# A change to a kernel

A Trainium2 kernel in raw Bass. Each change is traced through the code before it is run; then its result is given, and at the end why.

## The inputs

From the reference program:

~~~python
D_MODEL = 1024
BATCH = 1
SEQ = 256
DEPTH = 2
DEC_BATCH = 8
DEC_SEQ = 4
PAST_LEN = 2048
PAGE_SIZE = 128
N_A_LAYERS = DEPTH // 2
N_B_LAYERS = DEPTH - N_A_LAYERS
N_DENSE = (DEPTH + 1) // 2
N_MOE = DEPTH // 2
CONV_CH = D_MODEL
CONV_W = 31
HEAD_DIM = 64
N_HEADS = D_MODEL // HEAD_DIM
N_KV_HEADS = 4
GROUP = N_HEADS // N_KV_HEADS
WINDOW = 128
BLOCK = WINDOW
NUM_BUCKETS = 32
MAX_DISTANCE = 128
D_FF = 2816
N_EXPERTS = 8
TOP_K = 2
D_FF_EXPERT = 3584
EPS = 1e-6
kernel_name = 'yoco_conformer_swa_sink_moe_step'
_drawn_inputs = setup_inputs
def setup_inputs(seed: int = 0) -> dict:
    key = jax.random.key(seed)
    ks = iter(jax.random.split(key, 40))
    def nrm(shape, scale):
        return jax.random.normal(next(ks), shape, jnp.float32) * scale
    def gain(shape):
        return 1.0 + nrm(shape, 0.02)
    HD = N_HEADS * HEAD_DIM
    return {
        'x_prompt': nrm((BATCH, SEQ, D_MODEL), 1.0),
        'x_sample': nrm((DEC_BATCH, DEC_SEQ, D_MODEL), 1.0),
        'state_conv': nrm((N_A_LAYERS, DEC_BATCH, CONV_W - 1, CONV_CH), 0.5),
        'cache_k_win': nrm((DEC_BATCH, WINDOW, N_KV_HEADS, HEAD_DIM), 1.0),
        'cache_v_win': nrm((DEC_BATCH, WINDOW, N_KV_HEADS, HEAD_DIM), 1.0),
        'g_conv_norm': gain((N_A_LAYERS, D_MODEL)),
        'w_pw1': nrm((N_A_LAYERS, D_MODEL, 2 * CONV_CH), D_MODEL ** -0.5),
        'b_pw1': nrm((N_A_LAYERS, 2 * CONV_CH), 0.02),
        'w_dw': nrm((N_A_LAYERS, CONV_W, CONV_CH), CONV_W ** -0.5),
        'b_dw': nrm((N_A_LAYERS, CONV_CH), 0.02),
        'g_ln': gain((N_A_LAYERS, CONV_CH)),
        'b_ln': nrm((N_A_LAYERS, CONV_CH), 0.02),
        'w_pw2': nrm((N_A_LAYERS, CONV_CH, D_MODEL), CONV_CH ** -0.5),
        'b_pw2': nrm((N_A_LAYERS, D_MODEL), 0.02),
        'g_kv_norm': gain((D_MODEL,)),
        'w_kv': nrm((D_MODEL, 2 * N_KV_HEADS * HEAD_DIM), D_MODEL ** -0.5),
        'g_k_norm': gain((HEAD_DIM,)),
        'g_attn_norm': gain((N_B_LAYERS, D_MODEL)),
        'w_q': nrm((N_B_LAYERS, D_MODEL, HD), D_MODEL ** -0.5),
        'g_q_norm': gain((N_B_LAYERS, HEAD_DIM)),
        'sinks': nrm((N_B_LAYERS, N_HEADS), 1.0),
        'w_o': nrm((N_B_LAYERS, HD, D_MODEL), HD ** -0.5),
        'rel_bias': nrm((NUM_BUCKETS, N_HEADS), 0.5),
        'g_ffn_norm': gain((N_DENSE, D_MODEL)),
        'w_gate': nrm((N_DENSE, D_MODEL, D_FF), D_MODEL ** -0.5),
        'w_up': nrm((N_DENSE, D_MODEL, D_FF), D_MODEL ** -0.5),
        'w_down': nrm((N_DENSE, D_FF, D_MODEL), D_FF ** -0.5),
        'g_moe_norm': gain((N_MOE, D_MODEL)),
        'w_router': nrm((N_MOE, D_MODEL, N_EXPERTS), D_MODEL ** -0.5),
        'w_e_gate': nrm((N_MOE, N_EXPERTS, D_MODEL, D_FF_EXPERT), D_MODEL ** -0.5),
        'w_e_up': nrm((N_MOE, N_EXPERTS, D_MODEL, D_FF_EXPERT), D_MODEL ** -0.5),
        'w_e_down': nrm((N_MOE, N_EXPERTS, D_FF_EXPERT, D_MODEL), D_FF_EXPERT ** -0.5),
    }
def setup_inputs(seed=0):
    import zlib
    import numpy as np
    out = dict(_drawn_inputs(seed))
    spreads = {}
    factors = {'g_kv_norm': 8.09,
     'g_attn_norm': 27.073,
     'g_q_norm': 35.761,
     'sinks': 18.446,
     'g_ffn_norm': 3.633,
     'b_ln': 2.754,
     'g_moe_norm': 8.0}
    for name, (base, spread) in spreads.items():
        noise = np.random.default_rng([zlib.crc32(name.encode()), seed]).standard_normal(out[name].shape)
        drawn = base * np.exp(spread * noise) if base else spread * noise
        out[name] = __import__('jax').numpy.asarray(drawn.astype(out[name].dtype))
    for name, factor in factors.items():
        out[name] = (out[name] * factor).astype(out[name].dtype)
    return out
~~~

## The kernel

This version passes the check below. Parts that the changes do not touch are left out, as marked.

~~~python
from contextlib import ExitStack
import numpy as np
import concourse.bass as bass
from concourse import mybir
F32 = mybir.dt.float32
F32R = mybir.dt.float32r
I32 = mybir.dt.int32
ALU = mybir.AluOpType
ACT = mybir.ActivationFunctionType
AX = mybir.AxisListType
P = 128
D = 1024
KT_D = D // P
SEQ, NB, DS = 256, 8, 4
NS = NB * DS
T = SEQ + NS
TT = [(0, 128), (128, 128), (256, NS)]
CW = 31
HD, NH, NKV, GR = 64, 16, 4, 4
WIN = 128
FF, FE, NE, TOP_K = 2816, 3584, 8, 2
FT = FF // P
FH = FT // 2
EPS = 1e-6
MASKED = -1e30
UNIT = 2048
BPU = UNIT // P
CH = 256
NCH = FE // CH
UPE = 3 * NCH
LAND, RING = 6, 4
RAW = 4
SLOTS = 128
PASSES = -(-T // SLOTS)
GATES_AT = KT_D + 2
NOT_HERE = 4096.0
PE_CONV = 3
POOL_CONV = 1
DVE_CONV = KT_D - PE_CONV
TAPS_BETWEEN = 6
TAPS = 8
GROUPS = [range(a, min(a + TAPS, CW)) for a in range(0, CW, TAPS)]
DOWN_UNITS = -(-KT_D * FH // BPU)
U_PW1 = 0
U_PW2 = U_PW1 + KT_D
U_GU = [U_PW2 + KT_D // 2, 0]
U_DOWN = [U_GU[0] + FH, 0]
U_GU[1] = U_DOWN[0] + DOWN_UNITS
U_DOWN[1] = U_GU[1] + FH
U_K = U_DOWN[1] + DOWN_UNITS
U_V = U_K + 1
U_Q = U_V + 1
U_O = U_Q + KT_D // 2
DENSE = U_O + KT_D // 2
DOWN_LAST = KT_D * FH - BPU * (DOWN_UNITS - 1)
VEC = {}
# ... lines 57 to 62 left out
NVEC = _at
CON = {}
# ... lines 65 to 69 left out
NCON = _at
NREL = 33
RLEN = 384
def build(nc, io):
    with ExitStack() as ctx:
        def sb(name, shape, dt=F32, stack=ctx):
            return stack.enter_context(nc.sbuf_tensor(name, shape, dt))
        def sem(name):
            return ctx.enter_context(nc.semaphore(name))
        bank = [ctx.enter_context(nc.psum_tensor(f"bank{i}", [P, 512], F32)) for i in range(8)]
        STAT, MEAN = bank[7], bank[6]
# ... lines 81 to 83 left out
        X = sb("X", [P, KT_D, T])
# ... lines 85 to 93 left out
        def phase(*tensors):
            phases[0] += 1
            with ExitStack() as stack:
                return [sb(f"{n}_{phases[0]}", s, dt, stack) for n, s, dt in tensors]
# ... lines 98 to 117 left out
        QZ = raw_flat[:, 0:16 * 64].rearrange("p (n b r) -> p n b r", n=2, b=NB)
# ... lines 119 to 122 left out
        pTn = stats[:].rearrange("p a t -> p (a t)")[0:NS, 0:512]
        moe = [("d_hi0", [P, UNIT], F32R), ("d_hi1", [P, UNIT], F32R),
               ("d_lo0", [P, UNIT], F32R), ("d_lo1", [P, UNIT], F32R),
               ("H_tok", [P, 3, D], F32), ("pick", [P, 3, SLOTS], F32), ("PG", [P, 3, SLOTS], F32),
               ("PT", [SLOTS, T], F32), ("slot_of", [P, 3, PASSES * NE + 1], F32),
               ("gate_of", [P, 3, PASSES * NE + 1], F32), ("lg", [P, 6, 3, NE], F32), ("rt", [P, 3], F32),
               ("cmp", [P, 2, 3, NE, NE], F32), ("top", [P, 16], F32), ("trips", [1, 2], I32)]
        (d_hi0, d_hi1, d_lo0, d_lo1, H_tok, pick, PG, PT, slot_of, gate_of, lg, rt, cmp_, top, trips,
         xe_hi, xe_lo, silu_g, he, heT_hi, heT_lo, oe) = phase(
            *moe, ("xe_hi", [P, D], F32R), ("xe_lo", [P, D], F32R), ("silu_g", [P, CH], F32),
            ("he", [SLOTS, CH], F32), ("heT_hi", [P, CH], F32R), ("heT_lo", [P, CH], F32R),
            ("oe", [SLOTS, D], F32))
        Hm = phase(*moe, ("Hm", [P, KT_D, T], F32))[-1]
        d_hi, d_lo = [d_hi0, d_hi1], [d_lo0, d_lo1]
        def v(name, k=0, n=1):
            a = VEC[name][0] + k
            return vec[:, a:a + n]
        def c(name):
            return con[:, CON[name][0]:CON[name][1]]
        ident = c("ident")
# ... lines 143 to 149 left out
        d_used = sem("d_used")
# ... lines 151 to 180 left out
        hm_ready, lg_done, lg_ready, htok_done, htok_ready, ex_ready, sel_ready, pos_done, route_ready = (
            sem(n) for n in ("hm_ready", "lg_done", "lg_ready", "htok_done", "htok_ready", "ex_ready",
                             "sel_ready", "pos_done", "route_ready"))
        PG_ready = sem("PG_ready")
        P_ready, gathered, xe_hi_ready, xe_ready, PT_done, PT_ready = (
            sem(n) for n in ("P_ready", "gathered", "xe_hi_ready", "xe_ready", "PT_done", "PT_ready"))
        esilu_ready, he_ready, heT_done, heT_hi_ready, heT_ready = (
            sem(n) for n in ("esilu_ready", "he_ready", "heT_done", "heT_hi_ready", "heT_ready"))
        oe_ready, y_done, y_added = (
            sem(n) for n in ("oe_ready", "y_done", "y_added"))
        stored, conv_stored, kv_stored = sem("stored"), sem("conv_stored"), sem("kv_stored")
        STEPS = [(0, 0), (0, 1), (1, 0), (1, 1), None, (2, 0), (2, 1), (3, 0), (3, 1)]
        TURNS = [0]
# ... lines 194 to 196 left out
        OUT_STEPS = [i for i, _step in enumerate(STEPS) if _step is None or _step[0] % 2 == 1]
        FIRST_UNITS = [(0, 0), (0, 1), (1, 0), (1, 1)]
        def sample_out(rows, ng, i):
            return bank[6][rows, 256 * ng:256 * ng + 256].rearrange("p (b i g t) -> p i g b t", b=NB, i=2, g=GR)[:, i]
        def sample_rows(dst, rows, ng):
            return dst[rows, GR * ng:GR * ng + GR, SEQ:T].rearrange("p g (b t) -> p g b t", b=NB)
        def h_number(a, k):
            return KT_D * a + k if a < 3 else 3 * KT_D + 2 * k + (a - 3)
        def toeplitz(head, n_heads, rows, first, cols):
            per_head = P * RLEN
            return bass.AP(tensor=io["rel_rows"].tensor, offset=head * per_head + first,
                           ap=[[RLEN - 1, rows], [per_head, n_heads], [1, cols]])
        block = ctx.enter_context(nc.Block())
        @block.sync
        def _(sp):
            for i in range(4):
                sp.dma_start(X[:, 2 * i:2 * i + 2, :], io["x"][:, 2 * i:2 * i + 2, :]).then_inc(in_x[i], 16)
            for n in range(DENSE):
                if n >= LAND:
                    sp.wait_ge(split, n - LAND + 1)
                cols = UNIT
                if n in (U_DOWN[0] + DOWN_UNITS - 1, U_DOWN[1] + DOWN_UNITS - 1):
                    cols = DOWN_LAST * P
                sp.dma_start(land[n % LAND][:, 0:cols], io["w_dense"][n, :, 0:cols]).then_inc(landed[n % LAND], 16)
            def expert_pass(first_trip):
                with sp.Fori(0, NE) as e:
                    trip = sp.snap(first_trip + e)
                    for u in range(UPE):
                        ch, j = divmod(u, 3)
                        if u < LAND:
                            sp.wait_ge(split, DENSE - LAND + 1 + u)
                        if j < 2:
                            sp.wait_ge(split, trip * (2 * NCH) + (DENSE + 2 * (ch - 2) + j + 1))
                        else:
                            sp.wait_ge(d_split, trip * NCH + (ch + 1))
                        slot = (DENSE + u) % LAND
                        sp.dma_start(land[slot][:], io["w_expert"][bass.ds(e, 1), u, :, :].rearrange(
                            "a p n -> (a p) n")).then_inc(landed[slot], 16)
            expert_pass(0)
            sp.wait_ge(route_ready, 1)
            passes = sp.value_load(trips[0:1, 0:1], min_val=1, max_val=PASSES)
            with sp.If(passes > 1):
                with sp.Fori(1, passes) as p:
                    expert_pass(p * NE)
            n_trips = sp.value_load(trips[0:1, 1:2], min_val=NE, max_val=PASSES * NE)
            for half in range(2):
                sp.wait_ge(y_added, n_trips * KT_D + 4 * (half + 1))
                sp.dma_start(io["y"][:, 4 * half:4 * half + 4, :], X[:, 4 * half:4 * half + 4, :]).then_inc(stored, 16)
            sp.wait_ge(stored, 32)
            sp.wait_ge(conv_stored, 32)
            sp.wait_ge(kv_stored, 80)
        @block.tensor
        def _(pe):
            def mm3(out, w, x, start, stop):
                pe.matmul(out, w[0], x[0], start=start, stop=False)
                pe.matmul(out, w[0], x[1], start=False, stop=False)
                return pe.matmul(out, w[1], x[0], start=False, stop=stop)
            def wblock(n, i):
                a, b = i * P, (i + 1) * P
                return w_hi[n % RING][:, a:b], w_lo[n % RING][:, a:b]
            def H(k, a=0, b=T):
                return H_hi[:, k, a:b], H_lo[:, k, a:b]
            def G(k):
                return G_hi[:, k, :], G_lo[:, k, :]
            def wait_h(a, k):
                m = h_number(a, k)
                pe.wait_ge(h_ready[m % 2], m // 2 + 1)
            def mean_part(q, k):
                pe.wait_ge(sq_ready, KT_D * q + k + 1)
                pe.matmul(STAT[:, 0:T], c("mean_d"), sq[:, k % 2, :], start=(k == 0),
                          stop=(k == KT_D - 1)).then_inc(sq_summed, 1)
# ... lines 268 to 373 left out
            def head_mean(i):
                pe.wait_ge(kq_sq, i + 1)
                if i >= 2:
                    pe.wait_ge(kq_sd, i - 1)
                pe.matmul(bank[4 + i % 2][:, 0:T], c("mean_head"), sq[:, i % 2, :], start=True,
                          stop=True).then_inc(kq_ms, 1)
# ... lines 380 to 491 left out
            def route_sums(k):
                pe.wait_ge(sq_ready, KT_D * 4 + k + 1)
                pe.wait_ge(hm_ready, k + 1)
                if k == 0:
                    pe.wait_ge(PT_ready, 1)
                    pe.matmul(STAT[:, 0:32], ident, PT[:, 0:32], start=True, stop=False)
                for i, (t0, nt) in enumerate(TT):
                    last = pe.matmul(STAT[0:nt, i:i + 1], sq[:, k % 2, t0:t0 + nt], c("mean_d")[:, 0:1],
                                     start=False, stop=False)
                last.then_inc(sq_summed, 1)
                for i, (t0, nt) in enumerate(TT):
                    last = pe.matmul(STAT[0:nt, 8 + NE * i:8 + NE * i + NE], Hm[:, k, t0:t0 + nt], router[:, k, :],
                                     start=False, stop=False)
                if k == KT_D - 1:
                    pe.matmul(STAT[:, 0:32], ident, PT[:, 0:32], start=False, stop=True).then_inc(lg_done, 1)
            def to_tokens(k):
                if k >= 4:
                    pe.wait_ge(htok_ready, 3)
                for i, (t0, nt) in enumerate(TT):
                    last = pe.transpose(bank[4 + i][0:nt, P * (k % 4):P * (k % 4) + P], Hm[:, k, t0:t0 + nt], ident)
                if k % 4 == 3:
                    last.then_inc(htok_done, 1)
# ... lines 514 to 542 left out
                m = TT[j][1]
                last = pe.matmul(STAT[:, 64:64 + NE], c("ones")[0:m, :], sel[0:m, j, :], start=(j == 0), stop=(j == 2))
            last.then_inc(pos_done, 1)
            def gather(h):
                for k in range(4):
                    for j, (t0, nt) in enumerate(TT):
                        last = pe.matmul(bank[4 + h][:, P * k:P * k + P],
                                         H_tok[0:nt, j, (4 * h + k) * P:(4 * h + k + 1) * P],
                                         pick[0:nt, j, :], start=(j == 0), stop=(j == 2))
                last.then_inc(gathered, 1)
            def turn_gates():
                for j, (t0, nt) in enumerate(TT):
                    last = pe.transpose(bank[7][:, t0:t0 + nt], PG[0:nt, j, :], ident[0:nt, 0:nt])
                last.then_inc(PT_done, 1)
            pe.wait_ge(htok_ready, 6)
            pe.wait_ge(P_ready, 1)
            gather(0)
            gather(1)
            pe.wait_ge(route_ready, 1)
            n_trips = pe.value_load(trips[0:1, 1:2], min_val=NE, max_val=PASSES * NE)
            def back(trip, k, out=bank[7], banks=1):
                pe.wait_ge(oe_ready, trip * 2 + 2)
                pe.wait_ge(PT_ready, trip + 1)
                if k >= banks:
                    pe.wait_ge(y_added, trip * KT_D + (k - banks + 1))
                pe.matmul(out[:, 0:T], oe[:, P * k:P * k + P], PT[:, :], start=True, stop=True).then_inc(y_done, 1)
            with pe.Fori(0, n_trips) as trip:
                def gate_up(ch, h):
                    n = DENSE + 2 * ch + h
                    pe.wait_ge(split, trip * (2 * NCH) + n + 1)
                    for k in range(4):
                        kk = 4 * h + k
                        last = mm3(bank[ch % 2][:, :], (xe_hi[:, kk * P:kk * P + P], xe_lo[:, kk * P:kk * P + P]),
                                   (w_hi[n % RING][:, 512 * k:512 * k + 512], w_lo[n % RING][:, 512 * k:512 * k + 512]),
                                   kk == 0, kk == KT_D - 1)
                    last.then_inc(used, 1)
                def turn(ch):
                    pe.wait_ge(he_ready, trip * NCH + ch + 1)
                    for k in range(2):
                        last = pe.transpose(bank[6][:, P * k:P * k + P], he[:, P * k:P * k + P], ident)
                    last.then_inc(heT_done, 1)
                def down(ch):
                    pe.wait_ge(heT_ready, trip * NCH + ch + 1)
                    if ch == 0:
                        pe.wait_ge(oe_ready, trip * 2 + 2)
                    pe.wait_ge(d_split, trip * NCH + ch + 1 + 2)
                    for h in range(2):
                        for k in range(2):
                            a = D * k + 512 * h
                            last = mm3(bank[2 + h][:, :], (heT_hi[:, P * k:P * k + P], heT_lo[:, P * k:P * k + P]),
                                       (d_hi[ch % 2][:, a:a + 512], d_lo[ch % 2][:, a:a + 512]),
                                       ch == 0 and k == 0, ch == NCH - 1 and k == 1)
                    last.then_inc(d_used, 1)
                pe.wait_ge(xe_ready, trip * 2 + 1)
                gate_up(0, 0)
                pe.wait_ge(xe_ready, trip * 2 + 2)
                gate_up(0, 1)
                for ch in range(NCH):
# ... lines 601 to 603 left out
                        gate_up(ch + 1, 1)
                    else:
                        with pe.If(trip < n_trips - 1):
                            pe.wait_ge(P_ready, trip + 2)
                            gather(0)
                        turn(ch)
                        with pe.If(trip < n_trips - 1):
                            gather(1)
                    down(ch)
                    if 1 <= ch <= KT_D:
                        back(trip, ch - 1)
                    if ch == GATES_AT:
                        pe.wait_ge(PG_ready, trip + 1)
                        pe.wait_ge(y_added, trip * KT_D + KT_D)
                        turn_gates()
            for k in range(KT_D):
                back(n_trips, k, bank[4 + k % 4], 4)
        @block.scalar
        def _(act):
# ... lines 623 to 625 left out
            def hi_to(m):
                nonlocal n_hi
                while n_hi < min(m, DENSE):
                    n = n_hi
                    act.wait_ge(landed[n % LAND], 16 * (n // LAND + 1))
                    if n >= RING:
                        act.wait_ge(used, n - RING + 1)
                    cols = DOWN_LAST * P if n in (U_DOWN[0] + DOWN_UNITS - 1, U_DOWN[1] + DOWN_UNITS - 1) else UNIT
                    act.copy(w_hi[n % RING][:, 0:cols], land[n % LAND][:, 0:cols]).then_inc(hi_done, 1)
                    n_hi += 1
            def square(q, src, k):
                if KT_D * q + k >= 2:
                    act.wait_ge(sq_summed, KT_D * q + k - 1)
                act.activation(sq[:, k % 2, :], src[:, k, :], ACT.Square).then_inc(sq_ready, 1)
            def root(q):
                act.wait_ge(sq_summed, KT_D * (q + 1))
                act.activation(sd[:], STAT[:, 0:T], ACT.Sqrt, bias=c("eps")).then_inc(sd_ready, 1)
            def h_hi(a, k, dst):
                m = h_number(a, k)
                act.wait_ge(raw_ready, m + 1)
                act.copy(dst[:, k, :], raw[:, m % RAW, :]).then_inc(h_hi_ready, 1)
# ... lines 647 to 655 left out
            def tap(w):
                act.wait_ge(u_ready, 1)
                x, scale = Up[:, 0, w:w + SEQ], w_dw[:, 0, w:w + 1]
                if w == 0:
                    act.activation(C[:, 0, 0:SEQ], x, ACT.Identity, scale=scale, bias=v("b_dw", 0)).then_inc(tap_ready, 1)
                else:
                    if w > 4:
                        act.wait_ge(tap_added, w - 4)
                    act.activation(prod[:, w % 4, :], x, ACT.Identity, scale=scale).then_inc(tap_ready, 1)
# ... lines 665 to 727 left out
            def head_copy(i):
                act.wait_ge(kq_done, i + 1)
                act.copy(K[:, i, :] if i < 2 else Q[:, i - 2, :], bank[i if i < 2 else (i - 2) % 4][:, 0:T]).then_inc(kq_copied, 1)
            def head_square(i):
                src = K[:, i, :] if i < 2 else Q[:, i - 2, :]
                act.wait_ge(kq_scaled, i + 1)
                if i >= 2:
                    act.wait_ge(kq_ms, i - 1)
                act.activation(sq[:, i % 2, :], src, ACT.Square).then_inc(kq_sq, 1)
            def head_root(i):
                act.wait_ge(kq_ms, i + 1)
                if i >= 2:
                    act.wait_ge(kq_ready, i - 1)
                act.activation(raw[:, 2 + i % 2, :], bank[4 + i % 2][:, 0:T], ACT.Sqrt, bias=c("eps")).then_inc(kq_sd, 1)
# ... lines 742 to 799 left out
            for s in range(len(STEPS)):
# ... lines 801 to 816 left out
                if s == 0:
                    act.wait_ge(kq_ready, 2 + KT_D)
                    per_head = P * RLEN
                    for two in range(2):
                        for dst, first, cols in ((bias_c, P - 1, WIN), (bias_n, 2 * P - 1, DS)):
                            act.dma_start(dst[64 * two:64 * two + 64, :],
                                          bass.AP(tensor=io["rel_rows"].tensor, offset=first,
                                                  ap=[[per_head, NH], [RLEN - 1, DS], [1, cols]])).then_inc(in_bias_s, 16)
            o_hi(len(STEPS) - 1)
            def expert_hi(trip, ch, j):
                u = 3 * ch + j
                act.wait_ge(landed[(DENSE + u) % LAND], trip * (16 * UPE // LAND) + 16 * ((DENSE + u) // LAND + 1))
                if j < 2:
                    n = DENSE + 2 * ch + j
                    act.wait_ge(used, trip * (2 * NCH) + n - RING + 1)
                    act.copy(w_hi[n % RING][:], land[(DENSE + u) % LAND][:]).then_inc(hi_done, 1)
                else:
                    act.wait_ge(d_used, trip * NCH + ch + 1)
                    act.copy(d_hi[ch % 2][:], land[(DENSE + u) % LAND][:]).then_inc(d_hi_done, 1)
            def h_tok(h):
                if h == 0:
                    act.wait_ge(kv_stored, 80)
                act.wait_ge(htok_done, h + 1)
                for i, (t0, nt) in enumerate(TT):
                    act.copy(H_tok[0:nt, i, 512 * h:512 * h + 512], bank[4 + i][0:nt, :]).then_inc(htok_ready, 1)
            for k in range(KT_D):
                act.wait_ge(x_attn, k + 1)
                square(4, X, k)
                if k % 2 and k < KT_D - 1:
                    expert_hi(0, *FIRST_UNITS[k // 2])
                if k == 5:
                    h_tok(0)
            act.wait_ge(lg_done, 1)
            act.activation(rt[:], STAT[:, 0:3], ACT.Sqrt, bias=c("eps")).then_inc(sd_ready, 1)
            act.wait_ge(lg_ready, 1)
            act.activation(lg[:, 2], lg[:, 3], ACT.Exp).then_inc(ex_ready, 1)
            h_tok(1)
            expert_hi(0, *FIRST_UNITS[3])
            expert_hi(0, 0, 2)
            expert_hi(0, 1, 2)
            act.wait_ge(route_ready, 1)
            n_trips = act.value_load(trips[0:1, 1:2], min_val=NE, max_val=PASSES * NE)
            def xe_split(first, h):
                act.wait_ge(gathered, first + h + 1)
                act.copy(xe_hi[:, 512 * h:512 * h + 512], bank[4 + h][:, :]).then_inc(xe_hi_ready, 1)
            xe_split(0, 0)
            xe_split(0, 1)
            with act.Fori(0, n_trips) as trip:
                for ch in range(NCH):
                    act.wait_ge(used, trip * (2 * NCH) + DENSE + 2 * ch + 2)
                    act.activation(silu_g[:], bank[ch % 2][:, 0:CH], ACT.Silu).then_inc(esilu_ready, 1)
                    if ch == GATES_AT + 1:
                        act.wait_ge(PT_done, trip + 1)
# ... lines 870 to 876 left out
                    act.wait_ge(d_used, trip * NCH + ch + 2)
                    act.copy(heT_hi[:], bank[6][:, 0:CH]).then_inc(heT_hi_ready, 1)
                    if ch + 2 < NCH:
                        expert_hi(trip, ch + 2, 0)
# ... lines 881 to 885 left out
                    else:
                        with act.If(trip < n_trips - 1):
                            xe_split((trip + 1) * 2, 1)
                            expert_hi(trip, ch + 2, 0)
                            expert_hi(trip, NCH, 2)
                            expert_hi(trip, ch + 2, 1)
                act.wait_ge(d_used, trip * NCH + NCH + 2)
                act.copy(oe[:, 0:512], bank[2][:, :]).then_inc(oe_ready, 1)
                with act.If(trip < n_trips - 1):
                    expert_hi(trip, NCH + 1, 2)
        @block.vector
        def _(dve):
            count = [0]
            def seq(ins):
                count[0] += 1
                ins.then_inc(dve_seq, 1)
                dve.wait_ge(dve_seq, count[0])
            n_lo = 0
            def lo_to(m):
                nonlocal n_lo
                while n_lo < min(m, DENSE):
                    n = n_lo
                    cols = DOWN_LAST * P if n in (U_DOWN[0] + DOWN_UNITS - 1, U_DOWN[1] + DOWN_UNITS - 1) else UNIT
                    dve.wait_ge(hi_done, n + 1)
                    dve.tensor_tensor(w_lo[n % RING][:, 0:cols], land[n % LAND][:, 0:cols],
                                      w_hi[n % RING][:, 0:cols].bitcast(F32), ALU.subtract).then_inc(split, 1)
                    n_lo += 1
            def inverse_root(q):
                dve.wait_ge(sd_ready, q + 1)
                dve.reciprocal(rr[:], sd[:]).then_inc(rr_ready, 1)
                dve.wait_ge(rr_ready, q + 1)
            def h_lo_odd(a, k, hi, lo):
                m = h_number(a, k)
                dve.wait_ge(h_hi_ready, m + 1)
                dve.tensor_tensor(lo[:, k, :], raw[:, m % RAW, :], hi[:, k, :].bitcast(F32),
                                  ALU.subtract).then_inc(h_ready[1], 1)
            def gained(a, gain, k):
                m = h_number(a, k)
                dve.wait_ge(h_ready[m % 2], m // 2 - 1)
                dve.tensor_scalar(raw[:, m % RAW, :], X[:, k, :], v(gain, k), None, ALU.mult).then_inc(raw_ready, 1)
# ... lines 926 to 961 left out
            def sample_conv(j):
                out = C[:, j, SEQ:T]
                dve.wait_ge(win_ready, j + 1)
                seq(dve.tensor_reduce(out.rearrange("p (b t) -> p b t", b=NB), win[:], AX.X, ALU.add))
                dve.tensor_scalar(out, out, v("b_dw", j), None, ALU.add).then_inc(cs_ready, 1)
# ... lines 967 to 1057 left out
            def head_norm(i, out, gain):
                dve.wait_ge(kq_sd, i + 1)
                seq(dve.reciprocal(raw[:, i % 2, :], raw[:, 2 + i % 2, :]))
                dve.scalar_tensor_tensor(out=out, in0=out, scalar=gain, in1=raw[:, i % 2, :],
                                         op0=ALU.mult, op1=ALU.mult).then_inc(kq_ready, 1)
# ... lines 1063 to 1156 left out
            def expert_lo(trip, ch, j):
                n, slot = DENSE + 2 * ch + j, (DENSE + 3 * ch + j) % LAND
                dve.wait_ge(hi_done, trip * (2 * NCH) + n + 1)
                dve.tensor_tensor(w_lo[n % RING][:], land[slot][:], w_hi[n % RING][:].bitcast(F32),
                                  ALU.subtract).then_inc(split, 1)
            dve.wait_ge(kv_stored, 80)
            dve.memset(oe[:], 0.0).then_inc(oe_ready, 2)
            dve.memset(PT[:], 0.0).then_inc(PT_ready, 1)
            for d in range(KT_D):
                dve.wait_ge(wo_done, d + 1)
                dve.tensor_tensor(X[:, d, :], bank[d % 4][:, 0:T], X[:, d, :], ALU.add).then_inc(x_attn, 1)
                dve.wait_ge(x_attn, d + 1)
                dve.tensor_scalar(Hm[:, d, :], X[:, d, :], v("g_moe", d), None, ALU.mult).then_inc(hm_ready, 1)
                if d % 2 and d < KT_D - 1:
                    expert_lo(0, *FIRST_UNITS[d // 2])
            LG, SEL, EX, DIFF, TMP, COMB = (lg[:, i] for i in range(6))
            dve.wait_ge(sd_ready, 5)
            seq(dve.reciprocal(rt[:], rt[:]))
            dve.wait_ge(lg_done, 1)
            seq(dve.tensor_tensor(LG, STAT[:, 8:8 + 3 * NE].rearrange("p (i e) -> p i e", i=3),
                                  rt[:].unsqueeze(2).to_broadcast([P, 3, NE]), ALU.mult))
            seq(dve.tensor_reduce(top[:, 0:3], LG, AX.X, ALU.max))
            dve.tensor_tensor(DIFF, LG, top[:, 0:3].unsqueeze(2).to_broadcast([P, 3, NE]),
                              ALU.subtract).then_inc(lg_ready, 1)
            other = LG.unsqueeze(2).to_broadcast([P, 3, NE, NE])
            mine = LG.unsqueeze(3).to_broadcast([P, 3, NE, NE])
# ... lines 1183 to 1201 left out
                last = dve.tensor_scalar(slot_of[:, :, NE * p:NE * p + NE], TMP, -float(SLOTS * p), None, ALU.add)
            seq(last)
            def place(t):
                for i, (t0, nt) in enumerate(TT):
                    last = dve.tensor_scalar(pick[0:nt, i, :], c("iota")[0:nt, :], slot_of[0:nt, i, bass.ds(t, 1)],
                                             rt[0:nt, i:i + 1], ALU.is_equal, ALU.mult)
                last.then_inc(P_ready, 1)
                for i, (t0, nt) in enumerate(TT):
                    last = dve.tensor_scalar(PG[0:nt, i, :], c("iota")[0:nt, :], slot_of[0:nt, i, bass.ds(t, 1)],
                                             gate_of[0:nt, i, bass.ds(t, 1)], ALU.is_equal, ALU.mult)
                last.then_inc(PG_ready, 1)
            place(0)
            seq(dve.tensor_reduce(top[:, 8:9], STAT[:, 64:64 + NE], AX.X, ALU.max))
            seq(dve.tensor_scalar(top[:, 9:10], top[:, 8:9], SLOTS + 0.5, 1.0, ALU.is_gt, ALU.add))
            seq(dve.tensor_scalar(top[:, 10:11], top[:, 8:9], 2 * SLOTS + 0.5, None, ALU.is_gt))
            seq(dve.tensor_tensor(top[:, 11:12], top[:, 9:10], top[:, 10:11], ALU.add))
            seq(dve.tensor_scalar(top[:, 12:13], top[:, 11:12], float(NE), None, ALU.mult))
            dve.tensor_copy(trips[0:1, 0:2], top[0:1, 11:13]).then_inc(route_ready, 1)
            dve.wait_ge(route_ready, 1)
            n_trips = dve.value_load(trips[0:1, 1:2], min_val=NE, max_val=PASSES * NE)
            def xe_rest(first, h):
                dve.wait_ge(xe_hi_ready, first + h + 1)
                dve.tensor_tensor(xe_lo[:, 512 * h:512 * h + 512], bank[4 + h][:, :],
                                  xe_hi[:, 512 * h:512 * h + 512].bitcast(F32), ALU.subtract).then_inc(xe_ready, 1)
            def add_back(trip, k, src=bank[7]):
                dve.wait_ge(y_done, trip * KT_D + k + 1)
                dve.tensor_tensor(X[:, k, :], src[:, 0:T], X[:, k, :], ALU.add).then_inc(y_added, 1)
            expert_lo(0, *FIRST_UNITS[3])
            xe_rest(0, 0)
            xe_rest(0, 1)
            with dve.Fori(0, n_trips) as trip:
                for ch in range(NCH):
# ... lines 1234 to 1243 left out
                    dve.tensor_tensor(heT_lo[:], bank[6][:, 0:CH], heT_hi[:].bitcast(F32),
                                      ALU.subtract).then_inc(heT_ready, 1)
                    if ch + 2 < NCH:
                        expert_lo(trip, ch + 2, 0)
# ... lines 1248 to 1256 left out
                            expert_lo(trip, ch + 2, 1)
                    if 1 <= ch <= KT_D:
                        add_back(trip, ch - 1)
                dve.wait_ge(d_used, trip * NCH + NCH + 2)
                dve.tensor_copy(oe[:, 512:1024], bank[3][:, :]).then_inc(oe_ready, 1)
            for k in range(KT_D):
                add_back(n_trips, k, bank[4 + k % 4])
        @block.gpsimd
        def _(pool):
            def h_lo_even(a, tiles, hi, lo):
                for k in tiles:
                    pool.wait_ge(h_hi_ready, h_number(a, k) + 1)
                    pool.tensor_tensor(lo[:, k, :], raw[:, h_number(a, k) % RAW, :], hi[:, k, :].bitcast(F32),
                                       ALU.subtract).then_inc(h_ready[0], 1)
            def diagonals(m):
                for g, taps in enumerate(GROUPS):
                    if m >= 1:
                        pool.wait_ge(diag_used, len(GROUPS) * (m - 1) + g + 1)
                    pool.tensor_tensor(diag[:, g, 0:len(taps), :],
                                       ident.unsqueeze(1).to_broadcast([P, len(taps), P]),
                                       w_dw[:, DVE_CONV + m, taps[0]:taps[-1] + 1].unsqueeze(2).to_broadcast(
                                           [P, len(taps), P]), ALU.mult).then_inc(diag_ready, 1)
# ... lines 1279 to 1287 left out
            def add_tap(w):
                pool.wait_ge(tap_ready, w + 1)
                if w >= 2:
                    pool.wait_ge(tap_added, w - 1)
                out = C[:, 0, 0:SEQ]
                pool.tensor_tensor(out, out, prod[:, w % 4, :], ALU.add).then_inc(cg_ready if w == CW - 1 else tap_added, 1)
# ... lines 1294 to 1342 left out
            pool.dma_start(bass.AP(tensor=io["v_s"].tensor, offset=(WIN - DS) * 256,
                                   ap=[[WIN * 256, NB], [256, DS], [1, 256]]), V[0:NS, 2, :]).then_inc(kv_stored, 16)
            def expert_lo(trip, ch):
                slot = (DENSE + 3 * ch + 2) % LAND
                pool.wait_ge(d_hi_done, trip * NCH + ch + 1)
                pool.tensor_tensor(d_lo[ch % 2][:], land[slot][:], d_hi[ch % 2][:].bitcast(F32),
                                   ALU.subtract).then_inc(d_split, 1)
            pool.sem_inc(d_split, 2)
            expert_lo(0, 0)
            expert_lo(0, 1)
            pool.wait_ge(route_ready, 1)
            n_trips = pool.value_load(trips[0:1, 1:2], min_val=NE, max_val=PASSES * NE)
            with pool.Fori(0, n_trips) as trip:
                for ch in range(NCH):
                    if 2 <= ch + 1 < NCH:
                        expert_lo(trip, ch + 1)
                with pool.If(trip < n_trips - 1):
                    expert_lo(trip, NCH)
                    expert_lo(trip, NCH + 1)
def _t5_bucket(dist):
    n = np.maximum(dist, 0)
    exact = 16
    large = exact + (np.log(np.maximum(n, 1) / exact) / np.log(128 / exact) * (32 - exact)).astype(np.int32)
    return np.where(n < exact, n, np.minimum(large, 31)).astype(np.int32)
def _constants():
    con = np.zeros((P, NCON), np.float32)
    def put(name, a):
        lo, hi = CON[name]
        con[:, lo:hi] = a
# ... lines 1372 to 1389 left out
def _blocks(w):
    r, n = w.shape
    return w.reshape(r // P, P, n // P, P).transpose(0, 2, 1, 3)
def _layout(i):
    f = {k: np.asarray(a) for k, a in i.items()}
    ch = lambda a: a.reshape(KT_D, P).T
    x = np.concatenate([f["x_prompt"].reshape(SEQ, D), f["x_sample"].reshape(NS, D)])
    x = x.reshape(T, KT_D, P).transpose(2, 1, 0)
    parts = {
# ... lines 1399 to 1401 left out
        "g_moe": ch(f["g_moe_norm"]), "g_k": np.tile(f["g_k_norm"], 2)[:, None],
        "g_q": np.tile(f["g_q_norm"][0], 2)[:, None],
        "sink_row": np.tile(np.repeat(f["sinks"][0], DS), 2)[:, None],
        "sinks": np.tile(f["sinks"][0][None, :], (P, 1)),
# ... lines 1406 to 1445 left out
OUTS = {"y": [P, KT_D, T], "conv_p": [P, KT_D, CW - 1], "conv_s": [P, KT_D, NB, DS + CW - 1],
        "k_p": [P, 2, WIN], "k_s": [P, 2, NB, WIN + DS], "v_p": [WIN, 256], "v_s": [NB, WIN, 256]}
def kernel(**inputs):
# ... lines 1449 to 1452 left out
    io = {n[3:]: nc.dram_tensor(n, list(a.shape), F32, kind="ExternalInput").ap() for n, a in arrays.items()}
    for n, shape in OUTS.items():
        io[n] = nc.dram_tensor(f"out_{n}", shape, F32, kind="ExternalOutput").ap()
    io["rel_rows"] = nc.dram_tensor("rel_rows", [NH * P * RLEN], F32, kind="Internal").ap()
# ... lines 1457 to 1467 left out
~~~

## The check

Each version is built for the chip and then run in the instruction-level simulator with its race detector on. The run must end, and the outputs must be finite and agree with the reference within bounds. A version can fail by a data race, a semaphore race, a deadlock, NaN or inf, wrong values, a read of memory that it has not written, or a refusal by the build. The simulator fills memory that was never written with NaN and refuses most reads of bytes that still belong to an earlier tile.

## Change 1, to the kernel above

~~~diff
--- before.py
+++ after.py
@@ -123,16 +123,17 @@
         pTn = stats[:].rearrange("p a t -> p (a t)")[0:NS, 0:512]
         moe = [("d_hi0", [P, UNIT], F32R), ("d_hi1", [P, UNIT], F32R),
                ("d_lo0", [P, UNIT], F32R), ("d_lo1", [P, UNIT], F32R),
-               ("H_tok", [P, 3, D], F32), ("pick", [P, 3, SLOTS], F32), ("PG", [P, 3, SLOTS], F32),
-               ("PT", [SLOTS, T], F32), ("slot_of", [P, 3, PASSES * NE + 1], F32),
+               ("oe_hi", [SLOTS, D], F32R), ("oe_lo", [SLOTS, D], F32R), ("pick", [P, 3, SLOTS], F32),
+               ("PT", [SLOTS, T], F32R), ("tok", [P, 3, 2], F32), ("slot_row", [SLOTS, 1], I32),
+               ("slot_gate", [SLOTS, 1], F32), ("slot_of", [P, 3, PASSES * NE + 1], F32),
                ("gate_of", [P, 3, PASSES * NE + 1], F32), ("lg", [P, 6, 3, NE], F32), ("rt", [P, 3], F32),
                ("cmp", [P, 2, 3, NE, NE], F32), ("top", [P, 16], F32), ("trips", [1, 2], I32)]
-        (d_hi0, d_hi1, d_lo0, d_lo1, H_tok, pick, PG, PT, slot_of, gate_of, lg, rt, cmp_, top, trips,
-         xe_hi, xe_lo, silu_g, he, heT_hi, heT_lo, oe) = phase(
-            *moe, ("xe_hi", [P, D], F32R), ("xe_lo", [P, D], F32R), ("silu_g", [P, CH], F32),
-            ("he", [SLOTS, CH], F32), ("heT_hi", [P, CH], F32R), ("heT_lo", [P, CH], F32R),
-            ("oe", [SLOTS, D], F32))
-        Hm = phase(*moe, ("Hm", [P, KT_D, T], F32))[-1]
+        (d_hi0, d_hi1, d_lo0, d_lo1, oe_hi, oe_lo, pick, PT, tok, slot_row, slot_gate, slot_of, gate_of, lg, rt,
+         cmp_, top, trips, xe_hi, xe_lo, xt, silu_g, he, heT_hi, heT_lo) = phase(
+            *moe, ("xe_hi", [P, D], F32R), ("xe_lo", [P, D], F32R), ("xt", [SLOTS, D], F32),
+            ("silu_g", [P, CH], F32), ("he", [SLOTS, CH], F32), ("heT_hi", [P, CH], F32R), ("heT_lo", [P, CH], F32R))
+        Hm, H_tok, zero_row = phase(*moe, ("Hm", [P, KT_D, T], F32), ("H_tok", [P, 3, D], F32),
+                                    ("zero_row", [1, D], F32))[-3:]
         d_hi, d_lo = [d_hi0, d_hi1], [d_lo0, d_lo1]
         def v(name, k=0, n=1):
             a = VEC[name][0] + k
@@ -181,7 +182,10 @@
         hm_ready, lg_done, lg_ready, htok_done, htok_ready, ex_ready, sel_ready, pos_done, route_ready = (
             sem(n) for n in ("hm_ready", "lg_done", "lg_ready", "htok_done", "htok_ready", "ex_ready",
                              "sel_ready", "pos_done", "route_ready"))
-        PG_ready = sem("PG_ready")
+        h_stored, rt_inverse, htok_scaled, rows_placed, rows_ready, gates_ready, xt_ready, oe_hi_ready, zero_made, pick_zero, zero_stored, rows_seen = (
+            sem(n) for n in ("h_stored", "rt_inverse", "htok_scaled", "rows_placed", "rows_ready", "gates_ready",
+                             "xt_ready", "oe_hi_ready", "zero_made", "pick_zero",
+                             "zero_stored", "rows_seen"))
         P_ready, gathered, xe_hi_ready, xe_ready, PT_done, PT_ready = (
             sem(n) for n in ("P_ready", "gathered", "xe_hi_ready", "xe_ready", "PT_done", "PT_ready"))
         esilu_ready, he_ready, heT_done, heT_hi_ready, heT_ready = (
@@ -206,6 +210,7 @@
             per_head = P * RLEN
             return bass.AP(tensor=io["rel_rows"].tensor, offset=head * per_head + first,
                            ap=[[RLEN - 1, rows], [per_head, n_heads], [1, cols]])
+        h_rows = nc.dram_tensor("h_rows", [T + 1, D], F32, kind="Internal").ap()
         block = ctx.enter_context(nc.Block())
         @block.sync
         def _(sp):
@@ -493,8 +498,8 @@
                 pe.wait_ge(sq_ready, KT_D * 4 + k + 1)
                 pe.wait_ge(hm_ready, k + 1)
                 if k == 0:
-                    pe.wait_ge(PT_ready, 1)
-                    pe.matmul(STAT[:, 0:32], ident, PT[:, 0:32], start=True, stop=False)
+                    pe.wait_ge(pick_zero, 1)
+                    pe.matmul(STAT[:, 0:32], ident, pick[:, 0, 0:32], start=True, stop=False)
                 for i, (t0, nt) in enumerate(TT):
                     last = pe.matmul(STAT[0:nt, i:i + 1], sq[:, k % 2, t0:t0 + nt], c("mean_d")[:, 0:1],
                                      start=False, stop=False)
@@ -503,7 +508,7 @@
                     last = pe.matmul(STAT[0:nt, 8 + NE * i:8 + NE * i + NE], Hm[:, k, t0:t0 + nt], router[:, k, :],
                                      start=False, stop=False)
                 if k == KT_D - 1:
-                    pe.matmul(STAT[:, 0:32], ident, PT[:, 0:32], start=False, stop=True).then_inc(lg_done, 1)
+                    pe.matmul(STAT[:, 0:32], ident, pick[:, 0, 0:32], start=False, stop=True).then_inc(lg_done, 1)
             def to_tokens(k):
                 if k >= 4:
                     pe.wait_ge(htok_ready, 3)
@@ -543,21 +548,24 @@
                 m = TT[j][1]
                 last = pe.matmul(STAT[:, 64:64 + NE], c("ones")[0:m, :], sel[0:m, j, :], start=(j == 0), stop=(j == 2))
             last.then_inc(pos_done, 1)
-            def gather(h):
+            def gather(trip, h):
+                pe.wait_ge(xt_ready, 16 * (trip + 1))
                 for k in range(4):
-                    for j, (t0, nt) in enumerate(TT):
-                        last = pe.matmul(bank[4 + h][:, P * k:P * k + P],
-                                         H_tok[0:nt, j, (4 * h + k) * P:(4 * h + k + 1) * P],
-                                         pick[0:nt, j, :], start=(j == 0), stop=(j == 2))
+                    last = pe.transpose(bank[4 + h][:, P * k:P * k + P], xt[:, (4 * h + k) * P:(4 * h + k + 1) * P], ident)
                 last.then_inc(gathered, 1)
-            def turn_gates():
+            def slot_rows(out):
                 for j, (t0, nt) in enumerate(TT):
-                    last = pe.transpose(bank[7][:, t0:t0 + nt], PG[0:nt, j, :], ident[0:nt, 0:nt])
+                    last = pe.matmul(out[:, 0:2], pick[0:nt, j, :], tok[0:nt, j, :], start=(j == 0), stop=(j == 2))
+                last.then_inc(rows_placed, 1)
+            def turn_picks():
+                for j, (t0, nt) in enumerate(TT):
+                    last = pe.transpose(bank[7][:, t0:t0 + nt], pick[0:nt, j, :], ident[0:nt, 0:nt])
                 last.then_inc(PT_done, 1)
+            pe.wait_ge(P_ready, 1)
+            slot_rows(bank[0])
             pe.wait_ge(htok_ready, 6)
-            pe.wait_ge(P_ready, 1)
-            gather(0)
-            gather(1)
+            gather(0, 0)
+            gather(0, 1)
             pe.wait_ge(route_ready, 1)
             n_trips = pe.value_load(trips[0:1, 1:2], min_val=NE, max_val=PASSES * NE)
             def back(trip, k, out=bank[7], banks=1):
@@ -565,7 +573,10 @@
                 pe.wait_ge(PT_ready, trip + 1)
                 if k >= banks:
                     pe.wait_ge(y_added, trip * KT_D + (k - banks + 1))
-                pe.matmul(out[:, 0:T], oe[:, P * k:P * k + P], PT[:, :], start=True, stop=True).then_inc(y_done, 1)
+                if banks == 1 and k == 0:
+                    pe.wait_ge(gates_ready, trip + 1)
+                pe.matmul(out[:, 0:T], oe_hi[:, P * k:P * k + P], PT[:, :], start=True, stop=False)
+                pe.matmul(out[:, 0:T], oe_lo[:, P * k:P * k + P], PT[:, :], start=False, stop=True).then_inc(y_done, 1)
             with pe.Fori(0, n_trips) as trip:
                 def gate_up(ch, h):
                     n = DENSE + 2 * ch + h
@@ -604,18 +615,21 @@
                         gate_up(ch + 1, 1)
                     else:
                         with pe.If(trip < n_trips - 1):
-                            pe.wait_ge(P_ready, trip + 2)
-                            gather(0)
+                            gather(trip + 1, 0)
                         turn(ch)
                         with pe.If(trip < n_trips - 1):
-                            gather(1)
+                            gather(trip + 1, 1)
                     down(ch)
                     if 1 <= ch <= KT_D:
                         back(trip, ch - 1)
                     if ch == GATES_AT:
-                        pe.wait_ge(PG_ready, trip + 1)
                         pe.wait_ge(y_added, trip * KT_D + KT_D)
-                        turn_gates()
+                        turn_picks()
+                    if ch == GATES_AT + 1:
+                        with pe.If(trip < n_trips - 1):
+                            pe.wait_ge(P_ready, trip + 2)
+                            pe.wait_ge(PT_ready, trip + 2)
+                            slot_rows(bank[7])
             for k in range(KT_D):
                 back(n_trips, k, bank[4 + k % 4], 4)
         @block.scalar
@@ -837,8 +851,14 @@
                 if h == 0:
                     act.wait_ge(kv_stored, 80)
                 act.wait_ge(htok_done, h + 1)
+                if h == 1:
+                    act.wait_ge(rt_inverse, 1)
                 for i, (t0, nt) in enumerate(TT):
-                    act.copy(H_tok[0:nt, i, 512 * h:512 * h + 512], bank[4 + i][0:nt, :]).then_inc(htok_ready, 1)
+                    if h == 0:
+                        act.copy(H_tok[0:nt, i, 0:512], bank[4 + i][0:nt, :]).then_inc(htok_ready, 1)
+                    else:
+                        act.activation(H_tok[0:nt, i, 512:1024], bank[4 + i][0:nt, :], ACT.Identity,
+                                       scale=rt[0:nt, i:i + 1]).then_inc(htok_ready, 1)
             for k in range(KT_D):
                 act.wait_ge(x_attn, k + 1)
                 square(4, X, k)
@@ -851,6 +871,10 @@
             act.wait_ge(lg_ready, 1)
             act.activation(lg[:, 2], lg[:, 3], ACT.Exp).then_inc(ex_ready, 1)
             h_tok(1)
+            act.wait_ge(htok_scaled, 3)
+            act.wait_ge(htok_ready, 6)
+            for i, (t0, nt) in enumerate(TT):
+                act.dma_start(h_rows[t0:t0 + nt, :], H_tok[0:nt, i, :]).then_inc(h_stored, 16)
             expert_hi(0, *FIRST_UNITS[3])
             expert_hi(0, 0, 2)
             expert_hi(0, 1, 2)
@@ -890,7 +914,10 @@
                             expert_hi(trip, NCH, 2)
                             expert_hi(trip, ch + 2, 1)
                 act.wait_ge(d_used, trip * NCH + NCH + 2)
-                act.copy(oe[:, 0:512], bank[2][:, :]).then_inc(oe_ready, 1)
+                act.wait_ge(gates_ready, trip + 1)
+                for h in range(2):
+                    act.activation(oe_hi[:, 512 * h:512 * h + 512], bank[2 + h][:, :], ACT.Identity,
+                                   scale=slot_gate[:, 0:1]).then_inc(oe_hi_ready, 1)
                 with act.If(trip < n_trips - 1):
                     expert_hi(trip, NCH + 1, 2)
         @block.vector
@@ -1160,8 +1187,14 @@
                 dve.tensor_tensor(w_lo[n % RING][:], land[slot][:], w_hi[n % RING][:].bitcast(F32),
                                   ALU.subtract).then_inc(split, 1)
             dve.wait_ge(kv_stored, 80)
-            dve.memset(oe[:], 0.0).then_inc(oe_ready, 2)
-            dve.memset(PT[:], 0.0).then_inc(PT_ready, 1)
+            dve.memset(oe_hi[:].bitcast(F32), 0.0).then_inc(oe_ready, 1)
+            dve.memset(oe_lo[:].bitcast(F32), 0.0).then_inc(oe_ready, 1)
+            dve.memset(pick[:], 0.0).then_inc(pick_zero, 1)
+            dve.memset(PT[:].bitcast(F32), 0.0).then_inc(PT_ready, 1)
+            dve.memset(zero_row[:], 0.0).then_inc(zero_made, 1)
+            seq(dve.tensor_reduce(top[:, 13:14], c("before"), AX.X, ALU.add))
+            for i, (t0, nt) in enumerate(TT):
+                dve.tensor_scalar(tok[:, i, 0:1], top[:, 13:14], float(T - t0 - (P - 1)), None, ALU.add)
             for d in range(KT_D):
                 dve.wait_ge(wo_done, d + 1)
                 dve.tensor_tensor(X[:, d, :], bank[d % 4][:, 0:T], X[:, d, :], ALU.add).then_inc(x_attn, 1)
@@ -1171,7 +1204,8 @@
                     expert_lo(0, *FIRST_UNITS[d // 2])
             LG, SEL, EX, DIFF, TMP, COMB = (lg[:, i] for i in range(6))
             dve.wait_ge(sd_ready, 5)
-            seq(dve.reciprocal(rt[:], rt[:]))
+            dve.reciprocal(rt[:], rt[:]).then_inc(rt_inverse, 1)
+            dve.wait_ge(rt_inverse, 1)
             dve.wait_ge(lg_done, 1)
             seq(dve.tensor_tensor(LG, STAT[:, 8:8 + 3 * NE].rearrange("p (i e) -> p i e", i=3),
                                   rt[:].unsqueeze(2).to_broadcast([P, 3, NE]), ALU.mult))
@@ -1202,15 +1236,17 @@
                 last = dve.tensor_scalar(slot_of[:, :, NE * p:NE * p + NE], TMP, -float(SLOTS * p), None, ALU.add)
             seq(last)
             def place(t):
+                dve.tensor_copy(tok[:, :, 1:2], gate_of[:, :, bass.ds(t, 1)])
                 for i, (t0, nt) in enumerate(TT):
                     last = dve.tensor_scalar(pick[0:nt, i, :], c("iota")[0:nt, :], slot_of[0:nt, i, bass.ds(t, 1)],
-                                             rt[0:nt, i:i + 1], ALU.is_equal, ALU.mult)
+                                             None, ALU.is_equal)
                 last.then_inc(P_ready, 1)
-                for i, (t0, nt) in enumerate(TT):
-                    last = dve.tensor_scalar(PG[0:nt, i, :], c("iota")[0:nt, :], slot_of[0:nt, i, bass.ds(t, 1)],
-                                             gate_of[0:nt, i, bass.ds(t, 1)], ALU.is_equal, ALU.mult)
-                last.then_inc(PG_ready, 1)
+            def slot_row_of(n, src):
+                dve.wait_ge(rows_placed, n)
+                dve.tensor_scalar(slot_row[:], src[:, 0:1], -1.0, float(T), ALU.mult, ALU.add).then_inc(rows_ready, 1)
             place(0)
+            slot_row_of(1, bank[0])
+            dve.tensor_copy(slot_gate[:], bank[0][:, 1:2]).then_inc(gates_ready, 1)
             seq(dve.tensor_reduce(top[:, 8:9], STAT[:, 64:64 + NE], AX.X, ALU.max))
             seq(dve.tensor_scalar(top[:, 9:10], top[:, 8:9], SLOTS + 0.5, 1.0, ALU.is_gt, ALU.add))
             seq(dve.tensor_scalar(top[:, 10:11], top[:, 8:9], 2 * SLOTS + 0.5, None, ALU.is_gt))
@@ -1257,8 +1293,17 @@
                             expert_lo(trip, ch + 2, 1)
                     if 1 <= ch <= KT_D:
                         add_back(trip, ch - 1)
-                dve.wait_ge(d_used, trip * NCH + NCH + 2)
-                dve.tensor_copy(oe[:, 512:1024], bank[3][:, :]).then_inc(oe_ready, 1)
+                    if ch == GATES_AT + 2:
+                        with dve.If(trip < n_trips - 1):
+                            slot_row_of(trip + 2, bank[7])
+                for h in range(2):
+                    dve.wait_ge(oe_hi_ready, trip * 2 + h + 1)
+                    dve.scalar_tensor_tensor(out=oe_lo[:, 512 * h:512 * h + 512], in0=bank[2 + h][:, :],
+                                             scalar=slot_gate[:, 0:1], in1=oe_hi[:, 512 * h:512 * h + 512].bitcast(F32),
+                                             op0=ALU.mult, op1=ALU.subtract).then_inc(oe_ready, 1)
+                with dve.If(trip < n_trips - 1):
+                    dve.wait_ge(oe_ready, trip * 2 + 4)
+                    dve.tensor_copy(slot_gate[:], bank[7][:, 1:2]).then_inc(gates_ready, 1)
             for k in range(KT_D):
                 add_back(n_trips, k, bank[4 + k % 4])
         @block.gpsimd
@@ -1347,7 +1392,22 @@
                 pool.wait_ge(d_hi_done, trip * NCH + ch + 1)
                 pool.tensor_tensor(d_lo[ch % 2][:], land[slot][:], d_hi[ch % 2][:].bitcast(F32),
                                    ALU.subtract).then_inc(d_split, 1)
+            def gather_rows(trip):
+                pool.wait_ge(rows_ready, trip + 1)
+                pool.sem_inc(rows_seen, 1)
+                pool.indirect_dma_start(xt[:], None, h_rows[:, :],
+                                        bass.IndirectOffsetOnAxis(ap=slot_row[:, 0:1], axis=0)).then_inc(xt_ready, 16)
             pool.sem_inc(d_split, 2)
+            pool.wait_ge(zero_made, 1)
+            pool.dma_start(h_rows[T:T + 1, :], zero_row[:]).then_inc(zero_stored, 16)
+            pool.wait_ge(rt_inverse, 1)
+            for i, (t0, nt) in enumerate(TT):
+                pool.wait_ge(htok_ready, i + 1)
+                pool.tensor_scalar(H_tok[0:nt, i, 0:512], H_tok[0:nt, i, 0:512], rt[0:nt, i:i + 1], None,
+                                   ALU.mult).then_inc(htok_scaled, 1)
+            pool.wait_ge(h_stored, 48)
+            pool.wait_ge(zero_stored, 16)
+            gather_rows(0)
             expert_lo(0, 0)
             expert_lo(0, 1)
             pool.wait_ge(route_ready, 1)
@@ -1357,6 +1417,7 @@
                     if 2 <= ch + 1 < NCH:
                         expert_lo(trip, ch + 1)
                 with pool.If(trip < n_trips - 1):
+                    gather_rows(trip + 1)
                     expert_lo(trip, NCH)
                     expert_lo(trip, NCH + 1)
 def _t5_bucket(dist):
~~~

### Trace

**1. The diff in order.**
- moe list: H_tok and PG leave; oe_hi, oe_lo, tok, slot_row and slot_gate enter; PT becomes F32R. xt joins the expert phase and oe leaves it; H_tok and zero_row join the Hm phase.
- Semaphores: PG_ready goes, twelve enter. DRAM h_rows [289, 1024] is added.
- PE: route_sums takes zeros from pick; gather transposes xt; slot_rows writes bank 0, later bank 7; turn_picks replaces turn_gates; back becomes two matmuls.
- ACT: h_tok(1) scales by rt, three stores to h_rows follow, and oe_hi is written from banks 2 and 3.
- DVE: memsets, tok, place, slot_row_of, slot_gate, oe_lo.
- Pool: zero row store, scaling of H_tok's first half, gather_rows.

**2. Overlay.** Bytes after moe: the expert phase has xe_hi 0–4096, xe_lo to 8192, xt to 12288, silu_g to 13312, he to 14336, heT to 16384. The other phase has Hm 0–9216, H_tok to 21504, zero_row to 25600. Does xt land on live data? It covers Hm's tail and part of H_tok row 0. `gather_rows(0)` follows `pool.wait_ge(h_stored, 48)`. The stores follow `act.wait_ge(htok_ready, 6)`, which follows htok_done 2, hence PE's last reads of Hm. silu_g, he and heT come only after xt_ready, by way of gathered and xe_ready. zero_row lies past all of them. The overlay holds.

**3. Space and older tenants.** The moe list shrinks by about 5.6 KB and the second phase ends at 25600 where the first formerly ended at 16384, so the peak of these two grows by about 3.6 KB. The total cannot be formed. The new early memsets of oe_hi, oe_lo and zero_row come after `dve.wait_ge(kv_stored, 80)` and all of DVE's attention work. Which attention buffers lie beneath is in omitted lines, so this remains an open risk.

**4. Row numbers.** `tok[:, i, 0:1]` is the row sum of "before" plus T − t0 − 127. If that constant is the strict prefix matrix used as lhsT, row p sums to 127 − p, giving T − t0 − p. slot_row is then 288 − (288 − t0 − p) = t0 + p. An empty slot sums to 0 and gives 288, the zero row, inside T + 1 rows. _constants is left out, so strictness is not shown. The reduction into top[:, 13:14] is completed by `seq` before use; tok is not read again by DVE. PE reads it after P_ready, raised by a later instruction of the same FIFO engine.

**5. Zeros for the routing sums.** `pe.wait_ge(pick_zero, 1)` covers the read of pick. place(0) overwrites pick only after DVE's wait on lg_done, raised by the last such matmul. No overlap.

**6. H_tok scaling.** Old pick carried rt; now H_tok does. ACT copies half 0 raw, and Pool waits `htok_ready, i + 1` and rt_inverse, then scales in place; each core stays on its own partitions. Half 1 waits `rt_inverse, 1` on ACT. Could ACT waiting on htok_scaled 3 stall Pool's supply? Before the scaling Pool needs only zero_made, rt_inverse and htok_ready 1–3, all raised earlier. rt_inverse needs sd_ready 5, which ACT raises before h_tok(1). No cycle.

**7. First gather.** PE: P_ready 1, slot_rows(bank[0]), rows_placed 1. DVE writes slot_row, rows_ready 1, then slot_gate, gates_ready 1. Pool holds h_stored 48 and zero_stored 16, then issues the gather; xt_ready reaches 16. The DMA page requires the full count before dependent use, and `pe.wait_ge(xt_ready, 16 * (trip + 1))` with one gather in flight meets it. Bank 0's next writer, gate_up(0, 0), waits xe_ready 1, which DVE raises after reading bank 0. Banks 4 and 5 are free after `htok_ready, 6`. The STAT[:, 64:72] reduction precedes route_ready, for which PE waits before any bank 7 write.

**8. Middle trip, bank 7.** At trip t, ch 10, PE waits y_added 8t + 8 and runs turn_picks; pick for t was awaited through P_ready t + 1. ACT copies PT at ch 11 and PT_ready becomes t + 2. At PE's end of ch 11, `pe.wait_ge(PT_ready, trip + 2)` keeps slot_rows off ACT's read of bank 7. DVE reads column 0 at ch 12 and column 1 at the end of the trip. Can the next back overwrite column 1 first? `pe.wait_ge(gates_ready, trip + 1)` at k = 0 stops it: the counter starts at 1 and gains one per trip. The PSUM page's collision rule is kept.

**9. Where place(trip + 1) runs.** Its call is in omitted lines. The old version overwrote PG, which turn_gates read, so it already had to follow PT_done; the same order now protects pick. PE needs P_ready t + 2 at the end of ch 11, earlier than the old ch 13. If place comes before DVE's wait for turn(12), no cycle forms. A later position would stall, but no printed line shows that.

**10. Next gather and deadlock.** Pool finishes expert_lo up to 13, then waits rows_ready t + 2, from DVE's ch 12. PE at ch 13 waits xt_ready 16(t + 2). Does Pool's expert_lo(13) need PE's ch 13? `act.wait_ge(d_used, trip * NCH + ch + 1)` with ch 13 asks 14, and counting two at the start, down(11) meets it. ACT's exact place for that copy is partly omitted; nothing printed puts it behind PE's ch 13 gather. Units 14 and 15 follow gather_rows and are needed only next trip. On the last trip both sides skip by the same condition, so counts agree.

**11. xt and slot_row reuse.** PE's transposes of xt for trip t precede slot_rows for t + 1 in PE order, and matmuls complete in order, so rows_placed orders the new write. slot_row is rewritten only after that, and the prior gather's completion was already awaited on PE. Both are protected.

**12. oe.** The memsets raise oe_ready to 2, and each trip adds 2 from DVE alone. ACT writes oe_hi after d_used of the last down, behind back(t, 0..7) on PE. oe_lo waits `oe_hi_ready, trip * 2 + h + 1`, so DVE and ACT touch different banks, or the same one in turn. down(0) of the next trip waits oe_ready 2t + 4, so banks 2 and 3 are read out. slot_gate is replaced after `oe_ready, trip * 2 + 4`, hence after both of ACT's reads. Finally back(n_trips, …) waits oe_ready and PT_ready at matching counts.

**13. Legality and values.** Pool touches no PSUM. One PSUM tensor feeds each DVE instruction. PT's 0 and 1 are exact in F32R, and the hi/lo pair carries the gate-weighted output. Whether the builder accepts F32R bytes first zeroed through a float32 view is not stated in the Trainium skill; later writes use F32R outputs.

**14. Weighing.** No printed line yields a fault. The riskiest access is the indirect write of xt over Hm and H_tok, closed by `pool.wait_ge(h_stored, 48)`; for bank 7 it is the gates_ready wait in back. Remaining doubt is in place's position, "before", and the tenants under the memsets. The forecast is a pass.

Verdict before the run: it passes the check (chance of passing: 66 in 100).

### Result

The version passed the check. It also gave the right result on a Trainium2 chip.

## Why change 1 passed

A near version deadlocked:

~~~text
DeadlockException: Deadlock detected!
simulate(): machine quiescent with 17 timeline(s) still parked — deadlock:
  Core 0: PL waits for DVE, DVE waits for ACT, ACT waits for SP, SP waits for PL.
  The program has branches, so an instruction said to be still to come may never run.
  Core 0: PL is stuck at I-8593 (EventSemaphore, just before kernel.py:1403): rt_inverse (Sem199) is 0 and must be >= 1. DVE I-7891 (Reci
~~~

From that version to this one (the hunks that bear on the fault; 3 others are left out):

~~~diff
--- before.py
+++ after.py
@@ -1394,8 +1395,10 @@
             def gather_rows(trip):
                 pool.wait_ge(rows_ready, trip + 1)
+                pool.sem_inc(rows_seen, 1)
                 pool.indirect_dma_start(xt[:], None, h_rows[:, :],
                                         bass.IndirectOffsetOnAxis(ap=slot_row[:, 0:1], axis=0)).then_inc(xt_ready, 16)
+            pool.sem_inc(d_split, 2)
             pool.wait_ge(zero_made, 1)
-            pool.dma_start(h_rows[T:T + 1, :], zero_row[:]).then_inc(h_stored, 16)
+            pool.dma_start(h_rows[T:T + 1, :], zero_row[:]).then_inc(zero_stored, 16)
             pool.wait_ge(rt_inverse, 1)
             for i, (t0, nt) in enumerate(TT):
@@ -1403,6 +1406,6 @@
                 pool.tensor_scalar(H_tok[0:nt, i, 0:512], H_tok[0:nt, i, 0:512], rt[0:nt, i:i + 1], None,
                                    ALU.mult).then_inc(htok_scaled, 1)
-            pool.sem_inc(d_split, 2)
-            pool.wait_ge(h_stored, 64)
+            pool.wait_ge(h_stored, 48)
+            pool.wait_ge(zero_stored, 16)
             gather_rows(0)
             expert_lo(0, 0)
~~~

The easiest place to break is Pool's new wait on routing, set in front of a credit that the weight loader needs early. `pool.sem_inc(d_split, 2)` now stands before `pool.wait_ge(zero_made, 1)` and `pool.wait_ge(rt_inverse, 1)`.

SP loads units in order. Unit u = 2 (ch 0, j 2) needs `d_split` at 1, and u = 5 needs 2; only that line supplies them before `expert_lo(0, 0)`. At k = 5 ACT runs `expert_hi(0, *FIRST_UNITS[2])`, unit u = 3, which SP issues after u = 2. ACT raises `sd_ready` for the reciprocal only after that loop.

In the near version the increment stood after the scaling loop, behind `rt_inverse`. The message names that wait: `rt_inverse (Sem199) is 0 and must be >= 1`, with PL waiting for DVE, DVE for ACT, ACT for SP and SP for PL. The message as shown names the engines of the other links but not their waits. By the printed code these are DVE's wait on `hi_done` in `expert_lo(0, *FIRST_UNITS[2])` at d = 5, which DVE meets before `dve.wait_ge(sd_ready, 5)` and the reciprocal; ACT's wait on `landed` for u = 3; and SP's wait on `d_split`. In the kernel before the change Pool had no such wait before the increment.

The rule comes from the code: a credit must not stand behind a wait that depends on its own use. The version also ran right on the chip.

The trace in hindsight. The forecast was right, but step 6, the deciding one for this fault, closed on too little. It listed what Pool waits for and what raises `sd_ready`, and did not follow ACT's `landed` wait to SP and back to `d_split`. Its printed claims hold for this version; step 10 used a starting count of two, but for `d_used`.

Step 3 is false in "all of DVE's attention work": the adds behind `dve.wait_ge(wo_done, d + 1)` follow the memsets. Its byte counts recount correctly from the tensor sizes alone: 5600 off the list, 3616 on the peak.

Steps 3, 4, 8, 9 and 10 rested partly on left-out lines. The pass settles for the checker the float32 zeroing of F32R tiles, `place`'s position, the row numbers and the space.

To carry over. When a change puts a new wait on an engine's queue, check which initial semaphore credits stand after it and whether another engine needs them, through the in-order load stream, before that wait can be met.
